# A change to a kernel

A Trainium2 kernel in Tile. Each change is traced through the code before it is run; then its result is given, and at the end why.

## The inputs

From the reference program:

~~~python
D_MODEL = 1024
BATCH = 1
SEQ = 256
DEPTH = 2
HEAD_DIM = 64
GDN_WIDTH = 3 * D_MODEL // 8
CONV_WIDTH = D_MODEL // 4
FOX_WIDTH = D_MODEL - GDN_WIDTH - CONV_WIDTH
MIX_WIDTH = GDN_WIDTH + CONV_WIDTH + FOX_WIDTH
GDN_HEADS = GDN_WIDTH // HEAD_DIM
FOX_HEADS = FOX_WIDTH // HEAD_DIM
GDN_SHORT_CONV = 4
GDN_CHUNK = 64
CONV_KERNEL = 31
FOX_BLOCK = 128
FFN_DENSE = ((8 * D_MODEL // 3 + 127) // 128) * 128
N_EXPERTS = 8
TOP_K = 2
FFN_EXPERT = 7 * D_MODEL // 2
MOE_BLOCK = 128
N_DENSE = (DEPTH + 1) // 2
N_MOE = DEPTH // 2
DEEPNORM_ALPHA = (2 * DEPTH) ** 0.25
DEEPNORM_BETA = (8 * DEPTH) ** -0.25
LN_EPS = 1e-5
NORM_EPS = 1e-6
IN_SIZES = (GDN_WIDTH, GDN_WIDTH, GDN_WIDTH, GDN_HEADS, GDN_HEADS, GDN_WIDTH,
            2 * CONV_WIDTH,
            FOX_WIDTH, FOX_WIDTH, FOX_WIDTH, FOX_HEADS)
IN_COLS = sum(IN_SIZES)
GRID_W = 64
CTX_LEN = 256
N_MIXERS = 4
Q_BLOCK = 128
ROPE_BASE = 10000.0
EPS = 1e-6
NEG_INF = -1e30
GQA_HEADS = 16
GQA_KV_HEADS = 4
def setup_inputs(seed=0):
    out = dict(first_inputs(seed))
    for name, value in second_inputs(seed + 1).items():
        if name != "x":
            out[name + "_2"] = value
    return out
def setup_inputs(seed=0):
    import zlib
    import numpy as np
    out = dict(_drawn_inputs(seed))
    spreads = {}
    factors = {'mix_scale': 3.266,
     'gdn_norm_w': 4.116,
     'cnv_dw_b': 5.077,
     'cnv_ln_g': 4.997,
     'cnv_ln_b': 8.0,
     'norm1_g_2': 8.0,
     'norm2_g_2': 6.481,
     'ffn_conv_b_2': 7.099,
     'gqa_q_norm_g_2': 8.0,
     'gqa_k_norm_g_2': 8.0,
     'mla_q_norm_g_2': 8.0,
     'mla_kv_norm_g_2': 8.0,
     'final_norm_g_2': 2.787}
    for name, (base, spread) in spreads.items():
        noise = np.random.default_rng([zlib.crc32(name.encode()), seed]).standard_normal(out[name].shape)
        drawn = base * np.exp(spread * noise) if base else spread * noise
        out[name] = jnp.asarray(drawn.astype(out[name].dtype))
    for name, factor in factors.items():
        out[name] = (out[name] * factor).astype(out[name].dtype)
    return out
~~~

## The kernel

This version passes the check below. Parts that the changes do not touch are left out, as marked.

~~~python
from itertools import chain
from contextlib import ExitStack
import numpy as np
import concourse.bass as bass
import concourse.tile as tile
from concourse import mybir
F32 = mybir.dt.float32
R = mybir.dt.float32r
U32 = mybir.dt.uint32
AF = mybir.ActivationFunctionType
OP = mybir.AluOpType
AX = mybir.AxisListType
PSUM = bass.MemoryType.PSUM
D = 1024
T = 256
# ... lines 16 to 33 left out
BESIDE_GQA = (0, 1)
# ... lines 35 to 46 left out
def rope_tables(rot):
    t = np.arange(T)
    row = (t // 64).astype(np.float32)
    col = (t % 64).astype(np.float32)
# ... lines 51 to 59 left out
        self.at = {}
# ... lines 61 to 67 left out
        self.at[name] = (self.n, a.shape[1])
# ... lines 69 to 75 left out
    same = (i[:, None] // 64) == (i[None, :] // 64)
# ... lines 77 to 117 left out
def pack(inp):
# ... lines 119 to 140 left out
    pv.add("cc", columns(g["c_ctx_2"]))
# ... lines 142 to 151 left out
    for l in range(2):
        for n, src in (("dtb", "gdn_dt_bias"), ("fb", "fox_f_bias"), ("alog", "gdn_a_log"), ("nw", "gdn_norm_w")):
# ... lines 154 to 156 left out
            rows.parts.append(v)
    for n, v in (("gq", g["gqa_q_norm_g_2"][0]), ("gk", g["gqa_k_norm_g_2"][0])):
        for m, v in ((n, v), (n + "s", v[GSWAP])):
            rows.at[m] = (rows.n, 64)
            rows.n += 64
            rows.parts.append(v.reshape(1, -1))
# ... lines 163 to 172 left out
    A["ctx"] = g["ctx_2"].reshape(T, D)
    A["final_g"] = g["final_norm_g_2"].reshape(1, D)
# ... lines 175 to 190 left out
class Net:
    def __init__(self, tc, A, cat, pat, rat, es):
# ... lines 193 to 197 left out
        self.raw = pool("raw", RB)
# ... lines 199 to 202 left out
        self.tp = pool("tp", 2, space=PSUM)
        self.C = self.V = self.Rw = self.M = None
        self.ident = self.cp.tile([128, 128], F32, name="ident")
        nc.sync.dma_start(self.ident, A["ident"])
# ... lines 207 to 228 left out
    def load_masks(self):
        if self.M is None:
            n = self.A["masks"].shape[1]
            self.M = self.mp.tile([128, n], mybir.dt.uint8, name="M")
            raw = self.raw.tile([128, 1024], F32, tag="raw", name="raw")
            self.nc.sync.dma_start(raw[:, :n], self.A["masks"])
            self.nc.vector.tensor_copy(self.M, raw[:, :n])
# ... lines 236 to 248 left out
    def tbank(self, name="tp"):
        return self.tp.tile([128, 512], F32, tag="tp", name=name)
    def small(self, n, tag, bufs=None):
        return self.sp.tile([128, n], F32, tag=tag, name=tag, bufs=bufs)
    def raw_tile(self):
        self.turn += 1
        pool = self.more if self.more is not None and self.turn * MORE % (RB + MORE) < MORE else self.raw
        return pool.tile([128, 1024], F32, tag="raw", name="raw")
    def unit(self, src, n, parts=1):
        nc = self.nc
        raw = self.raw_tile()
        nc.sync.dma_start(raw.rearrange("p (a b) -> p a b", a=parts) if parts > 1 else raw[:, :n], src)
        return self.unit_split(raw, n)
    def unit_split(self, raw, n):
        nc = self.nc
        hi = self.wp.tile([128, 1024], R, tag="hi", name="hi")
        nc.scalar.activation(hi[:, :n], raw[:, :n], AF.Copy)
        lo = self.wp.tile([128, 1024], R, tag="lo", name="lo")
        nc.vector.tensor_tensor(lo[:, :n], raw[:, :n], hi[:, :n].bitcast(F32), OP.subtract)
        return hi, lo
    def split(self, hi, lo, src):
        self.nc.scalar.activation(hi, src, AF.Copy)
# ... lines 271 to 282 left out
    def row(self, src, pool=None, tag="raw"):
        t = (pool or self.raw).tile([128, 1024], F32, tag=tag, name="row")
        self.nc.sync.dma_start(t, src.partition_broadcast(128))
        return t
    def ln_rows(self, kind, l, pool=None, tags=("raw", "raw")):
        return [self.row(self.A[f"ln_{kind}_{n}"][l:l + 1, :], pool, tag) for n, tag in zip("gb", tags)]
# ... lines 289 to 316 left out
    def down(self, lhs, src, fin):
        for _ in self.down_steps(lhs, src, range(lhs[0].shape[1]), fin):
            pass
    def mixer(self, l, x, xT):
        nc, tc = self.nc, self.tc
        mm = nc.tensor.matmul
        with ExitStack() as es:
# ... lines 324 to 326 left out
            ident = self.ident
            h64 = lambda ap: ap.rearrange("p (h d) -> p h d", d=64)
            s64 = lambda ap: ap[:, :, None].to_broadcast([128, ap.shape[1], 64])
# ... lines 330 to 341 left out
            nat = one([128, 2, 402], "nat")
# ... lines 343 to 361 left out
            i12 = ident[:, None, :].to_broadcast([128, 12, 128])
# ... lines 363 to 372 left out
            def proj(jb):
# ... lines 374 to 378 left out
                if jb < 9:
                    a = t256()
                    nc.scalar.activation(a, ps, AF.Copy, scale=cwh[:, 4 * jb + 3:4 * jb + 4])
# ... lines 382 to 387 left out
                elif jb < 15:
                    for ro in range(2):
                        h = 2 * ((jb - 9) % 3) + ro
                        src = ps[64 * ro:64 * ro + 64, :]
                        for half in range(2 if jb >= 12 else 1):
                            rr = slice(64 * half, 64 * half + 64)
                            nc.scalar.activation((kh if jb >= 12 else qs)[rr, h, :], src, AF.Copy)
# ... lines 395 to 398 left out
                elif jb < 17:
                    nc.scalar.activation(cv[:, jb - 15, :], ps, AF.Copy)
# ... lines 401 to 404 left out
            def proj_natural(n, wsrc, dst):
# ... lines 406 to 414 left out
                for t in range(2):
                    nc.scalar.activation(dst[:, t, :], acc[t][:, :n], AF.Copy)
            def decays_log():
                S = one([128, 2, 12], "S")
                bc2 = lambda ap: ap[:, None, :].to_broadcast([128, 2, ap.shape[1]])
                nc.vector.tensor_tensor(S[:, :, 0:6], nat[:, :, 0:6], bc2(self.r(f"dtb{l}")), OP.add)
                nc.vector.tensor_tensor(S[:, :, 6:12], nat[:, :, 12:18], bc2(self.r(f"fb{l}")), OP.add)
# ... lines 422 to 443 left out
                nc.scalar.activation(beta, nat[:, :, 6:12], AF.Tanh, scale=0.5)
                nc.vector.tensor_scalar(beta, beta, 0.5, 0.5, OP.mult, OP.add)
                nc.vector.tensor_scalar(nbeta, beta, -1.0, None, OP.mult)
            def output_gate(bb):
                gt = nat[:, bb, NGATE:NGATE + 384]
# ... lines 449 to 451 left out
                nc.vector.tensor_tensor(h64(gt), h64(gt), hnw[:, None, :].to_broadcast([128, 6, 64]), OP.mult)
            def running_sums():
                b = self.tbank()
# ... lines 455 to 464 left out
            def decays(q):
                rb = self.bank()
                for j in range(4):
                    u = 4 * q + j
                    bb, h = divmod(u, 6)
                    mm(rb[:, j * 128:j * 128 + 128], G[:, bb, h:h + 1].to_broadcast([128, 128]), self.c("trib"),
# ... lines 471 to 493 left out
            def transpose_norms():
                ssT = self.tbank()
                for bb in range(2):
                    nc.tensor.transpose(ssT[:12, bb * 128:bb * 128 + 128], invn[:, 12 * bb:12 * bb + 12], ident)
                nc.scalar.activation(inv, ssT[:12, :T], AF.Copy)
            def normalise(jb):
                bcst = self.tbank()
                mm(bcst[:, :T], self.c("selb", 12)[:, jb * 128:jb * 128 + 128], inv, start=True, stop=True)
                nc.vector.tensor_tensor(qkv[:, jb, :], qkv[:, jb, :], bcst[:, :T], OP.mult)
            def natural_kv(bb, kv):
                b = self.tbank()
                for p in range(3):
                    nc.tensor.transpose(b[:, p * 128:p * 128 + 128],
                                        qkv[:, 3 + 3 * kv + p, bb * 128:bb * 128 + 128], ident)
# ... lines 508 to 513 left out
            def grown(p):
                b = self.tbank()
                for bb in range(2):
                    for ro in range(2):
                        mm(b[64 * ro:64 * ro + 64, bb * 128:bb * 128 + 128],
                           G[:, bb, 2 * p + ro:2 * p + ro + 1].to_broadcast([128, 64]), self.c("trib"), start=True, stop=True)
# ... lines 520 to 541 left out
            def fox_front(h):
                cb = self.tbank("cb")
                gf = [G[:, kb, 6 + h:7 + h].to_broadcast([128, 128]) for kb in range(2)]
# ... lines 545 to 565 left out
            def fox_turn(h):
                lg = fox.pop(h)
                pt = self.tbank()
                for o in range(0, 384, 128):
                    nc.tensor.transpose(pt[:, o:o + 128], lg[:, o:o + 128], ident)
                pts = p2.tile([128, 384], F32, tag="pts", name="pts")
                nc.scalar.activation(pts, pt[:, :384], AF.Copy)
# ... lines 573 to 591 left out
            def level_mask(n, lv, w):
                return half(self.M[:, None, n * 128:n * 128 + 128], lv, w).to_broadcast([128, 4, 64 >> lv, 1 << lv])
            def half_bank(lv):
                return self.bank()[:, :256].rearrange("p (n b m) -> p n b m", n=4, m=2 ** lv)
            def level_first(lv, q):
# ... lines 597 to 602 left out
                else:
# ... lines 604 to 606 left out
                    nc.scalar.activation(Y[:, sl, :].rearrange("p n (b m) -> p n b m", m=2 ** lv), bv, AF.Copy)
            def turned(src, q):
                b = self.bank().rearrange("p (n s) -> p n s", n=4)
                for j in range(4):
                    nc.tensor.transpose(b[:, j, :], src[:, 4 * q + j, :], ident)
                return b
            def level_turn(q):
                nc.scalar.activation(Dn[:, 4 * q:4 * q + 4, :], turned(Dp, q), AF.Copy)
# ... lines 615 to 630 left out
            def put(blk, src, sc):
                nc.scalar.activation(mh[:, blk, :], src, AF.Copy, scale=sc)
                nc.vector.scalar_tensor_tensor(ml[:, blk, :], src, sc, mh[:, blk, :].bitcast(F32), OP.mult, OP.subtract)
            def put_transposed(p, blk, src):
                b = self.tbank()
                for bb in range(2):
                    nc.tensor.transpose(b[:, bb * 128:bb * 128 + 128], src[:, bb, p * 128:p * 128 + 128], ident)
                put(blk, b[:, :T], mix()[:, blk:blk + 1])
            def conv_norm():
                cn = ub
                for bb in range(2):
                    b = self.tbank()
                    for j in range(2):
                        nc.tensor.transpose(b[:, j * 128:j * 128 + 128], cv[:, j, bb * 128:bb * 128 + 128], ident)
# ... lines 645 to 652 left out
            def conv_out(j):
                b = self.tbank()
                for bb in range(2):
                    nc.tensor.transpose(b[:, bb * 128:bb * 128 + 128], ub[:, bb, j * 128:j * 128 + 128], ident)
# ... lines 657 to 667 left out
            steps = {
                "gates": lambda: proj_natural(402, f"wing{l}", nat), "foxv": lambda: proj_natural(384, f"winv{l}", fv),
# ... lines 670 to 693 left out
            for bb in range(2):
# ... lines 695 to 703 left out
                nc.scalar.activation(wT[:, :, bb * 128:bb * 128 + 128], b[:, :384].rearrange("p (a s) -> p a s", a=3), AF.Copy)
# ... lines 705 to 708 left out
            def beside(n):
# ... lines 710 to 715 left out
            def output_norm(bb):
# ... lines 717 to 723 left out
                nc.vector.tensor_tensor(o, o, nat[:, bb, NGATE:NGATE + 384], OP.mult)
                nc.vector.tensor_tensor(h64(o), h64(o), s64(rs), OP.mult)
            for c in range(4):
# ... lines 727 to 729 left out
                if c > 0:
                    ws = self.tbank()
# ... lines 732 to 734 left out
                    beside(1)
                if c < 3:
                    up = self.tbank()
# ... lines 738 to 747 left out
                if c < 3:
                    for hf in range(2):
                        rr = slice(64 * hf, 64 * hf + 64)
                        sv = St[rr, :, rr]
                        if c > 0:
                            nc.vector.tensor_tensor(sv, sv, eg[rr, :, 64 * c + 63:64 * c + 64].to_broadcast([64, 3, 64]), OP.mult)
# ... lines 754 to 756 left out
                nc.scalar.activation(osb[rows, bb, :], ob[rows, :384], AF.Copy)
                beside(1)
# ... lines 759 to 762 left out
            beside(2)
            run(LAST[4])
            beside(3)
# ... lines 766 to 777 left out
    def ffn(self, x, xT):
# ... lines 779 to 781 left out
        with ExitStack() as es:
# ... lines 783 to 788 left out
            def down(fb, hi, lo):
# ... lines 790 to 794 left out
            for fb in range(FB):
# ... lines 796 to 808 left out
                pend.append((fb, hi, lo))
                if len(pend) > 1:
                    down(*pend.pop(0))
                self.fill(4)
            self.drain()
            down(*pend.pop(0))
# ... lines 815 to 819 left out
    def moe_unit(self, base, u, plain=False):
# ... lines 821 to 823 left out
        raw = self.raw_tile()
        self.nc.sync.dma_start(raw, src)
        return raw,
    def dense_expert(self, p, base, gate, xT, ysum):
        nc = self.nc
        xh, xl = xT
        for g in range(7):
# ... lines 831 to 848 left out
            for t in range(2):
                tb = self.tbank()
                for f in range(4):
                    nc.tensor.transpose(tb[:, f * 128:f * 128 + 128], sa[:, t, f * 128:f * 128 + 128], self.ident)
# ... lines 853 to 869 left out
    def moe(self, x, keep):
        nc, tc = self.nc, self.tc
        mm = nc.tensor.matmul
        ident = self.ident
        right = lambda es, name, bufs=1: es.enter_context(tc.tile_pool(name=name, bufs=bufs, side="right"))
        with ExitStack() as es, ExitStack() as er, ExitStack() as ex:
# ... lines 876 to 889 left out
            nc.scalar.activation(lt, lb, AF.Copy)
            lb = self.tbank()
            for t in range(2):
                nc.tensor.transpose(lb[:, 8 * t:8 * t + 8], lt[:, t * 128:t * 128 + 128], ident[:8, :8])
# ... lines 894 to 930 left out
            wide = lambda ap: ap.to_broadcast([128, 2, 8])
# ... lines 932 to 947 left out
            ysum = pb.tile([128, 2, D], F32, name="ysum")
            nc.scalar.activation(ysum, x, AF.Copy, scale=ALPHA)
# ... lines 950 to 964 left out
            def pair_turn(p, sa):
                tb = self.tbank()
                for f in range(4):
                    nc.tensor.transpose(tb[:, f * 128:f * 128 + 128], sa[:, f * 128:f * 128 + 128], ident)
# ... lines 969 to 972 left out
            def stack_turn(p, sa, tanh, tag):
                tb = self.tbank()
# ... lines 975 to 982 left out
                if tanh:
# ... lines 984 to 986 left out
                    nc.scalar.activation(hi, hf, AF.Copy, scale=0.5)
# ... lines 988 to 993 left out
            def scatter(y, n):
                pt = p.tile([128, T], R, tag="pt", name="pt", bufs=1)
                nc.scalar.activation(pt, PT[:, n, :], AF.Copy)
                for h in range(2):
# ... lines 998 to 1001 left out
                    for t in range(2):
                        b = self.tbank()
# ... lines 1004 to 1008 left out
            def first_expert():
                ya = [dp.tile([128, D], F32, name=f"ya{i}") for i in range(2)]
                for g in range(7):
                    sp, ss = dp.tile([128, 512], F32, tag="esp", name="esp"), dp.tile([128, 2, 512], F32, tag="ess", name="ess")
                    for j in range(2):
# ... lines 1014 to 1023 left out
                        nc.scalar.activation(ss[:, j, :], ab[1], AF.Copy)
# ... lines 1025 to 1031 left out
                    for h in range(2):
# ... lines 1033 to 1042 left out
                        for i in range(2):
                            if g == 0:
                                nc.scalar.activation(ya[i][:, hs], yb[i], AF.Copy)
# ... lines 1046 to 1052 left out
            with tc.tile_pool(name="moeg", bufs=1) as p:
                xnh = p.tile([128, 2, D], R, name="xnh")
                xnl = p.tile([128, 2, D], R, name="xnl")
# ... lines 1056 to 1077 left out
                for n in range(0, 9, 2):
                    w = min(2, 9 - n)
                    b = self.tbank()
                    for j in range(w):
                        for t in range(2):
                            nc.tensor.transpose(b[:, j * T + t * 128:j * T + t * 128 + 128], slot(n + j, t).bitcast(F32), ident)
                    nc.scalar.activation(PT[:, n:n + w, :], b[:, :w * T].rearrange("p (a b) -> p a b", a=w), AF.Copy)
# ... lines 1085 to 1103 left out
            def sparse_unit(q, u):
# ... lines 1105 to 1125 left out
                while len(ready) < done[0] + AHEAD and len(ready) < len(order) and order[len(ready)][0] <= len(base) - 1:
                    nq, nu = order[len(ready)]
                    plain = nq > 2 and spent[1] > spent[0] + PLAIN
                    ready.append(self.moe_unit(base[nq], nu, plain))
# ... lines 1130 to 1136 left out
            def expert(q):
# ... lines 1138 to 1141 left out
                def down(g, h, last=None):
                    for f in range(4):
                        if f == 2 and g == 5:
                            h6.append(turn(last))
# ... lines 1146 to 1149 left out
                def up(g, last):
                    h = None
                    sa = p.tile([128, 2, 512], F32, tag="esa", name="esa")
                    for j in range(2):
# ... lines 1154 to 1162 left out
                        if not pairs:
                            nc.scalar.activation(sa[:, j, :], ab, AF.Copy)
# ... lines 1165 to 1173 left out
                for g in range(7):
                    sa, h = up(g, last)
                    if last is not None:
                        down(g - 1, h, sa)
                    last = sa
                    if g == 3 and q < 7:
                        base.append(load_base(q + 1))
                down(6, h6[0])
# ... lines 1182 to 1199 left out
    def context_project(self, pool, nat, va):
        self.nc.sync.dma_start(self.ctx, self.A["ctx"].rearrange("(t p) d -> p t d", p=128))
        W = self.split_tile(pool, [128, NK, T], "cgT")
        yield 0, 0, 2, 6
        for _ in self.modulated_steps(pool, [self.ctx[:, t, :] for t in range(2)], W, 0, 0, 0, "cc"):
            yield 0.9, 1, 0
        for q in (2, 0, 1):
            for _ in self.natural_steps(W, self.A["gqain"][4 * q:4 * q + 4], 512, 1, lambda _, t, a: self.gqa_keep(nat, va, q, t, a)):
                yield 2.6, 1.1, 1
    def context(self, keep, right):
        self.ctx = right(keep[0], "ctx").tile([128, 2, D], F32, name="ctx")
        kv = right(keep[1], "ctxkv")
        va = kv.tile([128, 2, 256], F32, name="gva")
        self.ctx_y = kv.tile([128, 2, D], F32, name="ctxy")
        keys = self.gqa_keys(kv)
        self.ctx_kv = keys, va
        with ExitStack() as es:
            nat = self.gqa_tiles(right(es, "ctxn"))
            with ExitStack() as ep:
                yield from self.context_project(right(ep, "ctxp", 2), nat, va)
            pool = right(es, "ctxa", 2)
            yield from self.key_steps(pool, nat, 0, keys)
            for a in (0, 8):
                yield from self.query_steps(pool, nat, 0, a)
            yield from self.context_attend(pool, nat, keys, va, self.ctx)
        S = [self.ctx[:, t, :] for t in range(2)]
        with ExitStack() as es:
            pool = right(es, "ctxo")
            W = self.split_tile(pool, [128, NK, T], "cw")
            for k in range(0, NK, 2):
                self.transposed_pair(self.ctx, W, 0, k)
                yield 0.5, 0.6, 0
            self.nc.sync.dma_start(self.ctx, self.A["ctx"].rearrange("(t p) d -> p t d", p=128))
            row = self.gate_row(pool, self.column(0, 2, "cc"))
            yield 1.7, 0, 2
            for _ in self.half_down(W, self.A["gqaout"], (0, 1), lambda t, h, a: self.gate_add(pool, row, S[t], h, a)):
# ... lines 1236 to 1238 left out
    def context_ffn(self, es, right, S):
        nc = self.nc
        pool = right(es, "ctxf", 2)
        yacc = self.ctx_y
        H = {}
        def down(f, h):
            hs = slice(h * 512, h * 512 + 512)
            wh, wl = self.unit(self.A["dn0"][f:f + 2, :, hs].rearrange("f p d -> p f d"), 1024, 2)
            for t in range(2):
# ... lines 1248 to 1252 left out
                if f == 0:
                    nc.scalar.activation(yacc[:, t, hs], acc, AF.Copy)
# ... lines 1255 to 1257 left out
        with ExitStack() as ew:
            hT = self.split_tile(right(ew, "ctxw"), [128, NK, T], "cfT")
            with ExitStack() as em:
                for _ in self.modulated_steps(right(em, "ctxm"), S, hT, 0, 0, 1, "cc"):
                    yield 0.9, 1, 0
            for fb in range(FB):
# ... lines 1264 to 1267 left out
                    for k in range(NK):
                        w = slice(k * 128, k * 128 + 128)
                        self.mm3(ps[j], wh[:, w], wl[:, w], hT[0][:, k, :], hT[1][:, k, :], k == 0, k == NK - 1)
                        if k % 4 == 3:
                            yield 1.3, 0.6, 0.5
                H[fb] = self.glu(pool, 0, fb, ps, True)
                yield 0, 2.3, 0
                if fb > 2 and fb % 2:
                    yield from down(fb - 3, 0)
                elif fb > 3:
                    yield from down(fb - 4, 1)
# ... lines 1279 to 1292 stand in the diff
        for _ in self.natural_steps(*a, **k):
            pass
    def natural_steps(self, hT, src, n, groups, emit, tiles=(0, 1), nk=NK, kk=2, ahead=()):
        hi, lo = hT
        step = (n + 511) // 512
        w = n // step
        for q in range(groups):
            acc = {t: [self.bank() for _ in range(step)] for t in tiles}
            for u in range(nk // kk):
                wh, wl = self.unit_split(ahead[u], kk * n) if q == 0 and u < len(ahead) else self.unit(src[q * (nk // kk) + u], kk * n)
                for j in range(kk):
                    k = kk * u + j
# ... lines 1305 to 1342 left out
    def ada(self, todo):
# ... lines 1344 to 1346 left out
        def columns(l, sec, h, acc):
            n = len(acc)
            rows = self.tbank()[:n, :]
# ... lines 1350 to 1358 left out
        for l, sec, vecs in todo:
            for h in range(2):
                acc = {v: self.adap.tile([128, 512], F32, tag="acc" + v, name="acc" + v) for v in vecs}
                for u in range(4):
                    raw = self.ada_unit(l, sec, u, h)
                    for j in range(2):
                        for v in vecs:
                            r = raw[:, j * 512:j * 512 + 512]
# ... lines 1367 to 1377 left out
    def column(self, *key):
        while key not in self.mod:
            next(self.side)
        return self.mod[key]
# ... lines 1382 to 1390 left out
    def silus(self):
# ... lines 1392 to 1394 left out
        for i, v in enumerate(("c", "cc")):
            self.silu[v] = self.silus2[:, :, i]
            self.nc.scalar.activation(self.silu[v], self.v(v), AF.Silu)
    def ada_products(self, l, sec):
        nc = self.nc
        cols = {v: self.cp.tile([128, NK], F32, name=f"ada{l}{sec}{v}") for v in ("c", "cc")}
        acc = {}
        for h in range(2):
            acc[h] = self.bank("ada")[:2, :]
            for u in range(4):
                raw = self.ada_unit(l, sec, u, h)
                for j in range(2):
                    nc.tensor.matmul(acc[h], self.silus2[:, 2 * u + j, :], raw[:, j * 512:j * 512 + 512], start=u + j == 0, stop=u + j == 4)
                yield
        last = [self.ada_turn(l, sec, h, acc[h], cols, self.raw.tile([128, 1024], F32, tag="raw", name="arow")[:2, :512])
# ... lines 1410 to 1418 left out
    def ada_turn(self, l, sec, h, rows, cols, row):
        nc = self.nc
        n = len(cols)
        nc.scalar.activation(row, rows, AF.Copy)
        yield
        b = self.tbank()
        for k in range(4):
            nc.tensor.transpose(b[:, n * k:n * k + n], row[:, k * 128:k * 128 + 128], self.ident[:n, :n])
# ... lines 1427 to 1429 left out
    def ada_unit(self, l, sec, u, h):
        raw = self.raw.tile([128, 1024], F32, tag="raw", name="raw")
        self.nc.sync.dma_start(raw.rearrange("p (k d) -> p k d", k=2),
                               self.A[f"ada{l}"][sec, 2 * u:2 * u + 2, :, h * 512:h * 512 + 512].rearrange("k p d -> p k d"))
        return raw
    def ada_column(self, l, sec, h, out, b):
        nc = self.nc
        o = slice(4 * h, 4 * h + 4)
        at = sec * NK + 4 * h
        col = out[:, o]
        nc.vector.tensor_tensor(col, b, self.v(f"adab{l}")[:, at:at + 4], OP.add)
        if sec in (1, 4):
            nc.vector.scalar_tensor_tensor(col, col, 1.0, self.v(f"n{1 if sec == 1 else 2}{l}")[:, o], OP.add, OP.mult)
    ADA0 = [(0, s, ("c", "cc")) for s in (3, 4, 5)]
    ADA1 = [(1, s, ("c",)) for s in (2, 3, 4, 5)]
    def adas(self, todo):
        with self.tc.tile_pool(name="ada", bufs=2) as self.adap:
# ... lines 1447 to 1461 stand in the diff
        tmp = pool.tile([128, 512], F32, tag="gtmp", name="gtmp", bufs=1)
        nc.vector.tensor_tensor(tmp, acc, g[:, hs], OP.mult)
        nc.vector.tensor_tensor(x[:, hs], x[:, hs], tmp, OP.add)
    def rms_rows(self, pool, src, n, tag):
        nc = self.nc
        sq = pool.tile([128, n], F32, tag=tag, name=tag, bufs=1)
        ss = self.small(1, "rss")
        nc.scalar.activation(sq, src, AF.Square, accum_out=ss)
        nc.vector.tensor_scalar(ss, ss, 1.0 / n, 1e-6, OP.mult, OP.add)
        self.pow_m_half(ss, 1)
        return ss
# ... lines 1473 to 1475 left out
    def modulated_steps(self, pool, xs, hT, at, l, which, v):
        nc = self.nc
        gs, sh = self.column(l, 3 * which + 1, v), self.column(l, 3 * which, v)
        dg = []
        for x in xs:
            rs = self.rms_rows(pool, x, D, "sqx")
            d = self.sp.tile([128, 128], F32, tag="diag", name="diag", bufs=2)
            nc.vector.tensor_scalar(d, self.ident, rs, None, OP.mult)
            dg.append(d)
        n = len(xs) * 128
        for k in range(0, NK, 2):
            b = self.tbank()
# ... lines 1488 to 1491 left out
            f = pool.tile([128, 2, T], F32, tag="modf", name="modf", bufs=2) if len(hT) > 1 else hT[0][:, k:k + 2, at:at + n]
# ... lines 1493 to 1497 left out
    def rotate(self, pool, out, src, cos, sin, rot, heads, tag):
# ... lines 1499 to 1501 left out
        for part in range(2):
# ... lines 1503 to 1505 left out
            for w in range(2):
                nc.vector.tensor_tensor(o[:, :, w, :], a[:, :, 1 - w, :], sn[:, None, w, :].to_broadcast([128, heads, q]), OP.mult)
        nc.vector.tensor_tensor(out, src, cos[:, None, :].to_broadcast([128, heads, rot]), OP.mult)
        nc.vector.tensor_tensor(out, out, t2, OP.add)
    def gqa_keep(self, nat, va, q, t, acc):
        nc = self.nc
        if q < 2:
            nc.scalar.activation(nat[t][:, 8 * q:8 * q + 8, :].rearrange("p h d -> p (h d)"), acc, AF.Copy)
        else:
            nc.scalar.activation(nat[t][:, 16:20, :].rearrange("p h d -> p (h d)"), acc[:, :256], AF.Copy)
            nc.scalar.activation(va[:, t, :], acc[:, 256:], AF.Copy)
# ... lines 1517 to 1520 left out
    def head_norm(self, pool, n, t, s, a, b):
# ... lines 1522 to 1535 left out
        else:
            nc.vector.tensor_tensor(sq, n, self.r(gn)[:, None, :].to_broadcast([128, m, 64]), OP.mult)
        nc.vector.tensor_tensor(n, sq, rs[:, :, None].to_broadcast([128, m, 64]), OP.mult)
    def query_steps(self, pool, nat, s, a):
        for t in range(2):
            self.head_norm(pool, nat[t], t, s, a, a + 8)
            yield 0, 2.4, 0
# ... lines 1543 to 1550 left out
    def key_steps(self, pool, nat, s, keys):
        nc = self.nc
        kh, kl = keys
        for t in range(2):
            self.head_norm(pool, nat[t], t, s, 16, 20)
            yield 0, 1.5, 0
        b = self.tbank()
        for j in range(2):
            for t in range(2):
                nc.tensor.transpose(b[:, j * T + t * 128:j * T + t * 128 + 128],
                                    nat[t][:, 16 + 2 * j:18 + 2 * j, :].rearrange("p h d -> p (h d)"), self.ident)
        bv = b.rearrange("p (j t) -> p j t", j=2)
        for ro in range(2):
            src = bv[64 * ro:64 * ro + 64]
            for half in range(2):
                rr = slice(64 * half, 64 * half + 64)
                nc.scalar.activation(kh[rr, ro:4:2, :], src, AF.Copy)
                nc.vector.tensor_tensor(kl[rr, ro:4:2, :], src, kh[rr, ro:4:2, :].bitcast(F32), OP.subtract)
        yield 0.5, 2.5, 0
    def attend(self, pool, oT, at, heads, logits, value, nb, beside, prepare, copies, after):
# ... lines 1571 to 1574 left out
        def score(h):
# ... lines 1576 to 1580 left out
            for t in range(2):
# ... lines 1582 to 1584 left out
                p = pool.tile([128, n], F32, tag="prob", name="prob", bufs=PROB)
                nc.scalar.activation(p, s, AF.Exp, bias=nm[:, t:t + 1], accum_out=sums[h // 8][:, t, h % 8:h % 8 + 1])
                P[h].append(p)
        def turn(h):
            ps = P.pop(h)
            pt = PT[h] = pool.tile([128, 2, nb, 128], F32, tag="pT", name="pT")
            for t in range(2):
                tb = self.tbank()
                for kb in range(nb):
                    nc.tensor.transpose(tb[:, kb * 128:kb * 128 + 128], ps[t][:, kb * 128:kb * 128 + 128], self.ident)
                copies[t](pt[:, t, :, :], tb[:, :n].rearrange("p (a b) -> p a b", a=nb))
        def mix(h):
# ... lines 1597 to 1607 left out
            on = pool.tile([128, 2, 512], F32, tag="on", name="on", bufs=1)
            for t in range(2):
                nc.vector.tensor_tensor(on[:, t, :].rearrange("p (h d) -> p h d", d=64), ob[g][t].rearrange("p (h d) -> p h d", d=64),
                                        sm[:, t, :, None].to_broadcast([128, 8, 64]), OP.mult)
# ... lines 1612 to 1614 left out
            for k in range(0, 4, 2):
                b = self.tbank()
                for j in range(2):
                    for t in range(2):
                        nc.tensor.transpose(b[:, (2 * j + t) * 128:(2 * j + t + 1) * 128],
                                            on[:, t, (k + j) * 128:(k + j + 1) * 128], self.ident)
                d = slice(4 * g + k, 4 * g + k + 2)
                self.split(oT[0][:, d, at:at + T], oT[1][:, d, at:at + T], b.rearrange("p (a t) -> p a t", a=2))
        for i in range(-3, heads + 1):
# ... lines 1624 to 1628 left out
            if i >= 0:
                next(beside, None)
    def head_pair(self, pool, nat, h):
        nc = self.nc
        b = self.tbank("qT")
        for t in range(2):
            nc.tensor.transpose(b[:, t * 128:t * 128 + 128], nat[t][:, h:h + 2, :].rearrange("p h d -> p (h d)"), self.ident)
        qs = []
        for ro in range(2):
            q = pool.tile([128, T], R, tag="gq", name="gq", bufs=4)
            src = b[64 * ro:64 * ro + 64, :T]
            nc.scalar.activation(q[:64], src, AF.Copy)
            nc.vector.tensor_tensor(q[64:], src, q[:64].bitcast(F32), OP.subtract)
            qs.append(q)
        return qs
    def gqa_attend(self, pool, oT, at, nat, keys, values, beside, after):
        nc = self.nc
        odd = []
        def prepare(h):
            if h % 2 == 0:
                odd.extend(self.head_pair(pool, nat, h))
# ... lines 1650 to 1658 left out
        self.attend(pool, oT, at, 16, logits, lambda h, kb: values[kb // 2][:, kb % 2, (h // 4) * 64:(h // 4) * 64 + 64], 4, beside,
                    prepare, (nc.scalar.copy, nc.scalar.copy), after)
    def context_attend(self, pool, nat, kv, va, out):
# ... lines 1662 to 1664 left out
        def prepare(h):
            if h % 2 == 0:
                Q[h], Q[h + 1] = self.head_pair(pool, nat, h)
# ... lines 1668 to 1681 left out
        def turn(h):
            p = P.pop(h)
            tb = self.tbank()
            for t in range(2):
                for kb in range(2):
                    nc.tensor.transpose(tb[:, (2 * t + kb) * 128:(2 * t + kb + 1) * 128], p[:, t, kb * 128:kb * 128 + 128], self.ident)
            pt = PT[h] = pool.tile([128, 4, 128], F32, tag="cpT", name="cpT")
            nc.scalar.copy(pt, tb.rearrange("p (a b) -> p a b", a=4))
        def mix(h):
# ... lines 1691 to 1697 left out
            if h % 4 == 3:
                nc.vector.reciprocal(sm, sm)
                o = slice((h // 4) * 256, (h // 4) * 256 + 256)
                nc.vector.tensor_tensor(out[:, :, o].rearrange("p t (h d) -> p t h d", d=64), ob.rearrange("p (t h d) -> p t h d", t=2, d=64),
                                        sm[:, :, :, None].to_broadcast([128, 2, 4, 64]), OP.mult)
# ... lines 1703 to 1710 left out
    def transposed_pair(self, x, hT, at, k):
        b = self.tbank()
        for j in range(2):
            for t in range(2):
                self.nc.tensor.transpose(b[:, (2 * j + t) * 128:(2 * j + t + 1) * 128], x[:, t, (k + j) * 128:(k + j + 1) * 128], self.ident)
# ... lines 1716 to 1724 left out
    def glu(self, pool, l, fb, ps, tanh=False):
# ... lines 1726 to 1728 left out
        for j in range(2):
# ... lines 1730 to 1735 left out
            c.append(cv)
        hi = pool.tile([128, T], R, tag="chi", name="chi", bufs=4)
        lo = pool.tile([128, T], R, tag="clo", name="clo", bufs=4)
        if tanh:
# ... lines 1740 to 1743 left out
            nc.scalar.activation(hi, c[0], AF.Copy, scale=0.5)
# ... lines 1745 to 1750 left out
    def conv_ffn(self, pool, l, S, hT, fill=0, beside=None):
        acc = [[self.bank("acc") for _ in range(2)] for _ in range(2)]
        pend = []
        def down(fb, hi, lo):
# ... lines 1755 to 1759 left out
        for fb in range(FB):
# ... lines 1761 to 1763 left out
            pend.append((fb, *self.glu(pool, l, fb, ps)))
            if len(pend) > 2:
                down(*pend.pop(0))
            self.fill(fill)
        row = self.gate_row(pool, self.column(l, 5, "c"))
        ws = [self.unit(self.A[f"dn{l}"][fb], 1024) for fb, _, _ in pend]
        for t in range(2):
            tk = slice(t * 128, t * 128 + 128)
            for h in range(2):
# ... lines 1773 to 1775 left out
                self.gate_add(pool, row, S[t], h, acc[t][h])
        if beside:
            beside()
    def lora(self, pool, nat, n, gcol, hT, at=0):
        nc = self.nc
        hi, lo = hT
        for a in nat:
# ... lines 1783 to 1785 left out
        for k in range(n // 128):
            b = self.tbank()
            for t in range(2):
                nc.tensor.transpose(b[:, t * 128:t * 128 + 128], nat[t][:, k * 128:k * 128 + 128], self.ident)
            nc.scalar.activation(hi[:, k, tk], b[:, :T], AF.Copy, scale=gcol[:, k:k + 1])
            nc.vector.scalar_tensor_tensor(lo[:, k, tk], b[:, :T], gcol[:, k:k + 1], hi[:, k, tk].bitcast(F32), OP.mult, OP.subtract)
    def mla_latent(self, pool, xs, hT, v, ck):
        ws = [self.unit(self.A["mlakv"][u], 576) for u in range(4)]
        self.modulated(pool, xs, hT, 0, 1, 0, v)
        self.natural_tiles(hT, ws, 288, lambda t, a: self.nc.scalar.activation(ck[t], a, AF.Copy), (0, 1))
# ... lines 1796 to 1800 left out
    def second(self, x, out, keep):
        nc, tc = self.nc, self.tc
        with ExitStack() as es:
# ... lines 1804 to 1806 left out
            S = [self.ctx[:, 0, :], self.ctx[:, 1, :], x[:, 0, :], x[:, 1, :]]
# ... lines 1808 to 1810 left out
            self.gqa_layer(S[2:], W, keep[1], lambda pool: self.mla_latent(pool, S[:2], C, "cc", ck))
# ... lines 1812 to 1816 left out
    def gqa_layer(self, S, W, keep, after):
        tc = self.tc
        with ExitStack() as es:
            with ExitStack() as e2:
                pool = e2.enter_context(tc.tile_pool(name="gqa", bufs=2))
                nat, keys, va = self.gqa_tiles(pool), self.gqa_keys(pool), pool.tile([128, 2, 256], F32, name="gva", bufs=1)
                beside = chain(*(self.ada_products(1, sec) for sec in BESIDE_GQA))
                for _ in range(10):
                    next(beside)
                self.rotations(pool)
                self.modulated(pool, S, W, 0, 0, 0, "c")
                project = lambda q, ahead=(): self.natural(W, self.A["gqain"][4 * q:4 * q + 4], 512, 1,
                                                           lambda _, t, a: self.gqa_keep(nat, va, q, t, a), ahead=ahead)
                project(2, self.ahead)
                k = self.key_steps(pool, nat, 1, keys)
                next(k), next(k)
                project(0)
                for _ in k:
                    pass
                for _ in self.query_steps(pool, nat, 1, 0):
                    pass
                project(1)
# ... lines 1839 to 1845 stand in the diff
            keep.close()
    def mla_layer(self, S, W, C, cck):
        nc, tc = self.nc, self.tc
        with ExitStack() as es:
            p1 = es.enter_context(tc.tile_pool(name="mlakv", bufs=1))
            va = p1.tile([128, 4, D], F32, name="mva")
            cT = self.split_tile(p1, [128, 2, 2 * T], "ckT")
            qT = self.split_tile(p1, [128, 3, T], "cqT")
            K = [[self.split_tile(p1, [128, 2 * T], f"mk{i}{ro}") for ro in range(2)] for i in range(2)]
            with ExitStack() as e2:
                self.adap = e2.enter_context(tc.tile_pool(name="ada1", bufs=2))
# ... lines 1857 to 1864 left out
            with ExitStack() as e2:
# ... lines 1866 to 1868 left out
                kb = self.tbank()
                for t, c in enumerate((*cck, *ck)):
# ... lines 1871 to 1876 left out
                    nc.tensor.transpose(kb[:32, t * 128:t * 128 + 128], kr, self.ident)
                cq = [pool.tile([128, 384], F32, tag="cq", name="cq") for _ in range(2)]
                ws = [self.unit(self.A["mlaq"][u], 768) for u in range(4)]
                self.natural_tiles(W, ws, 384, lambda t, a: nc.scalar.activation(cq[t], a, AF.Copy), (0, 1))
# ... lines 1881 to 1889 left out
            def prepare(h):
                if h % 2 == 0:
# ... lines 1892 to 1907 left out
                    table = lambda a: rot[a:a + 32, None, :].to_broadcast([32, 2, T])
                    nc.scalar.activation(f[:64], qb[:64], AF.Copy, scale=QKD ** -0.5)
# ... lines 1910 to 1914 left out
                    self.split(qh[:QKD], ql[:QKD], f[:QKD])
                    ready.extend((qh[:, ro * T:ro * T + T], ql[:, ro * T:ro * T + T], *ks[ro]) for ro in range(2))
                return ready.pop(0)
            def logits(h, qk):
                qh, ql, kh, kl = qk
                def f(t, s):
                    tk = slice(t * 128, t * 128 + 128)
                    self.mm3(s, qh[:QKD, tk], ql[:QKD, tk], kh[:QKD], kl[:QKD], True, True)
                return f
            first = [prepare(h) for h in range(2)]
            self.mla_values(cT, va, 1)
            row = []
# ... lines 1927 to 1933 stand in the diff
            for _ in down:
                pass
    def finish(self, S, out):
        nc = self.nc
        with ExitStack() as es:
            pool = es.enter_context(self.tc.tile_pool(name="fin", bufs=2))
            g = self.row(self.A["final_g"])
            for t in range(2):
                rs = self.rms_rows(pool, S[t], D, "fsq")
                nc.vector.scalar_tensor_tensor(S[t], S[t], rs, g, OP.mult, OP.mult)
                nc.sync.dma_start(out[t * 128:t * 128 + 128, :], S[t])
    def prepare(self):
# ... lines 1946 to 1948 left out
    def load_x(self):
        x = self.xp.tile([128, 2, D], F32, tag="x", name="x")
# ... lines 1951 to 1979 left out
def kernel(**inputs):
# ... lines 1981 to 1985 left out
    out = nc.dram_tensor("out_0_dram", (T, D), F32, kind="ExternalOutput").ap()
# ... lines 1987 to 1990 left out
    return r.results[0]["out_0_dram"].reshape(1, T, D)
~~~

## The check

Each version is built for the chip and then run in the instruction-level simulator with its race detector on. The run must end, and the outputs must be finite and agree with the reference within bounds. A version can fail by a data race, a semaphore race, a deadlock, NaN or inf, wrong values, a read of memory that it has not written, or a refusal by the build. The simulator fills memory that was never written with NaN and refuses most reads of bytes that still belong to an earlier tile. Tile gives a tile its slot at its first write; tiles of one tag take their slots in the order in which the code first writes them, while other ready work may be reordered; a deadlock over slots is found when the kernel is built.

## Change 1, to the kernel above

~~~diff
--- before.py
+++ after.py
@@ -1279,14 +1279,14 @@
         yield from down(FB - 4, 1)
         for h in range(2):
             yield from down(FB - 2, h)
-    def context_add(self):
-        nc = self.nc
-        row = self.gate_row(self.raw, self.column(0, 5, "cc"), "raw")
-        yield
-        for t in range(2):
-            for h in range(0, D, 512):
-                y, x = self.ctx_y[:, t, h:h + 512], self.ctx[:, t, h:h + 512]
-                nc.vector.tensor_tensor(y, y, row[:, h:h + 512], OP.mult)
+    def context_add(self, pool):
+        nc = self.nc
+        for h in range(2):
+            row = pool.tile([128, 2, T], F32, tag="modf", name="crow", bufs=2).rearrange("p a t -> p (a t)")
+            self.gate_half(row, self.column(0, 5, "cc"), h)
+            for t in range(2):
+                y, x = (a[:, t, 512 * h:512 * h + 512] for a in (self.ctx_y, self.ctx))
+                nc.vector.tensor_tensor(y, y, row, OP.mult)
                 nc.vector.tensor_tensor(x, x, y, OP.add)
                 yield
     def natural(self, *a, **k):
@@ -1447,15 +1447,17 @@
             self.side = self.ada(todo)
             self.drain()
     def gate_row(self, pool, col, tag="grow"):
-        nc = self.nc
         g = pool.tile([128, 1024], F32, tag=tag, name="grow", bufs=RB if tag == "raw" else 1)
         for h in range(2):
-            b = self.tbank()
-            for k in range(4):
-                nc.tensor.matmul(b[:, k * 128:k * 128 + 128], col[:, 4 * h + k:4 * h + k + 1].to_broadcast([128, 128]), self.ident,
-                                 start=True, stop=True)
-            nc.scalar.activation(g[:, h * 512:h * 512 + 512], b, AF.Copy)
+            self.gate_half(g[:, h * 512:h * 512 + 512], col, h)
         return g
+    def gate_half(self, g, col, h):
+        nc = self.nc
+        b = self.tbank()
+        for k in range(4):
+            nc.tensor.matmul(b[:, k * 128:k * 128 + 128], col[:, 4 * h + k:4 * h + k + 1].to_broadcast([128, 128]), self.ident,
+                             start=True, stop=True)
+        nc.scalar.activation(g, b, AF.Copy)
     def gate_add(self, pool, g, x, h, acc):
         nc = self.nc
         hs = slice(h * 512, h * 512 + 512)
@@ -1839,7 +1841,7 @@
                 row = self.gate_row(pool, self.column(0, 2, "c"))
                 down = self.half_down(W, self.A["gqaout"], (0, 1), lambda t, h, a: self.gate_add(pool, row, S[t], h, a))
                 self.gqa_attend(pool, W, 0, nat, [self.ctx_kv[0], keys], [self.ctx_kv[1], va],
-                                chain(self.query_steps(pool, nat, 1, 8), self.context_add(), beside), down)
+                                chain(self.query_steps(pool, nat, 1, 8), self.context_add(pool), beside), down)
                 for _ in chain(beside, down):
                     pass
                 after(pool)
@@ -1927,7 +1929,7 @@
             def gate():
                 for _ in range(8):
                     yield
-                row.append(self.gate_row(self.raw, self.column(1, 2, "c"), "raw"))
+                row.append(self.gate_row(pool, self.column(1, 2, "c")))
             down = self.half_down(oT, self.A["mlaout"], (0, 1), lambda t, h, a: self.gate_add(pool, row[0], S[t], h, a))
             self.attend(pool, oT, 0, 16, logits, lambda h, kb: va[:, kb, h * 64:h * 64 + 64], 4, gate(),
                         lambda h: first[h] if h < 2 else prepare(h), (nc.vector.tensor_copy, nc.scalar.copy), down)
~~~

### Trace

1. Hunks in order.
   - Hunk 1: `context_add` gains `pool`. The `[128,1024]` row in `self.raw` becomes two `[128,512]` halves under tag `"modf"` with `bufs=2`. The loops swap to h outer, t inner, and the bare `yield` after the row goes.
   - Hunk 2: the body of `gate_row` moves to `gate_half(g, col, h)`, which uses one `tp` PSUM tile, four matmuls and one activation.
   - Hunk 3: the call site passes `pool`, the `"gqa"` pool.
   - Hunk 4: `gate()` in `mla_layer` builds its row in `pool` under the default tag `"grow"` instead of in `self.raw`.

2. `gate_half` against the old body. For h=0, k=0..3 the operand is `col[:, k:k+1]` broadcast to `[128,128]`. The output is `b[:, k*128:k*128+128]`, so columns 0 to 511 of one `[128,512]` fp32 tile are all written: 2048 bytes, one bank. For h=1 the column index runs 4 to 7, the same as `4 * h + k`.
   - The moving operand is `self.ident`, and each matmul has `start=True, stop=True`. The Trainium skill says such a start clears written-bits over the whole bank but leaves the data. Nothing accumulates across the four disjoint column blocks, so the clearing does no harm.
   - The activation reads all 512 columns and writes `g`. In `gate_row`, `g` is `g[:, h*512:h*512+512]`, so the same bytes are written as before.
   - `nc` is defined in `gate_half` and no longer used in `gate_row`, whose remaining lines do not name it.

3. Shape of the new row. T is 256, so `pool.tile([128, 2, T], ...)` holds 512 fp32, and `.rearrange("p a t -> p (a t)")` gives a contiguous `[128,512]`. The activation writes PSUM `[128,512]` to SBUF `[128,512]`.
   - `y` and `x` come from `a[:, t, 512 * h:512 * h + 512]` on `[128,2,1024]` tiles, so each is `[128,512]`. The multiply is `y, y, row`, all SBUF, all partitions starting at 0. Both inputs start in the same quadrant, so the VectorE hazard on two SBUF inputs does not apply.

4. Values. The old code used `row[:, h:h+512]` for h in 0 and 512. The new code uses half 0 with columns 0–511 and half 1 with columns 512–1023.
   - Trips: (h=0,t=0), (0,1), (1,0), (1,1). Each block of `ctx_y` is multiplied once and added to `ctx` once, so swapping the loops changes no value.
   - `self.column(0, 5, "cc")` is called twice. `column` returns `self.mod[key]` once the key exists, so the second call takes no step of `self.side`.

5. Is `"modf"` already a tag of that pool with the same size? `gqa_layer` calls `self.modulated(pool, S, W, 0, 0, 0, "c")`, and `modulated_steps` allocates `pool.tile([128, 2, T], F32, tag="modf", name="modf", bufs=2) if len(hT) > 1`. `natural` is called with the same W and does `hi, lo = hT`, so W has two parts and the branch allocates. Shape, dtype and `bufs` agree, and the gqa pool does not grow. The body of `modulated` is left out, but it is given this pool.

6. Can the two slots of `"modf"` lock? The earlier users are the `f` tiles of `modulated`, all issued before `gqa_attend` and not held past their pair of k.
   - The first `crow` is written by ScalarE at h=0 and last read at (0,1). The second is written at h=1, in the other slot or after that release, and last read at (1,1).
   - The next users come from `after(pool)`, in `mla_latent`'s `modulated`, after `context_add` has finished. At no point does a first write need a tile whose readers are issued later. Tile orders the reuse through its releases, so neither a deadlock nor a stale read arises here.

7. Does `context_add` still finish inside the attention? The chain passed to `gqa_attend` is consumed only by `next(beside, None)`, for i = 0 to `heads`, which is 17 trips. The later drain is of the inner `beside` alone, so unfinished context work would be lost.
   - Before: one yield for the row plus four for the adds, five. Now: four, the first and the third each holding the matmuls of one half as well. The demand falls by one, so whatever fitted before still fits.
   - The final add precedes the final `yield`, so it is issued even if the generator is never resumed. `mla_latent` reads `S[:2]`, the `ctx` tiles, after that, in program order, and Tile tracks the dependency.

8. Removing one yield gives `ada_products` one trip earlier. Could that exhaust the PSUM banks? It holds up to two `self.bank("ada")` tiles through its eight unit steps, beside `ob` and logits banks. The bank pool's size and lines 1624–1628 are left out. The steps keep their order, and the rest is drained by `chain(beside, down)`. The code shows no wait on a later instruction, but the interleaving moves by one head and cannot be fully counted.

9. `gate_half` inside the attention uses `self.tp`, with 2 slots. Each use is four matmuls followed directly by its ScalarE copy. `turn` likewise follows its transposes with copies. At most two are live, and each reader is issued before the next claim, so `tp` stays in order.

10. The `mla_layer` row. `gate()` yields eight times and then appends. The ninth next falls at i = 8, the same trip as before, and `gate_add(pool, row[0], ...)` reads `row[0]` as before.
    - `pool` must be the pool handed to `self.attend(pool, ...)` and already used by `gate_add`; its opening is in omitted lines.
    - `gate_row(pool, col)` takes tag `"grow"` with `bufs=1`. It is called once and has no earlier holder in the printed attention code, so its slot is free at the first write. The pool stays open until `for _ in down` ends, unless an omitted line closes it.

11. Space. This `"grow"` adds 4 KiB per partition to the MLA attention pool, if no omitted line uses the tag there. `self.raw` keeps its RB slots, so nothing is given back. The total cannot be formed from the printed lines. This is the one place where a refusal could come from.

12. Weighing. The riskiest new access is `crow` sharing `"modf"` inside the gqa pool. It is closed by the identical `tag="modf"`, `bufs=2` allocation in `modulated_steps` and by the issue order of its users. The yield count moves the safe way. What remains open is the 4 KiB in the MLA pool first, then the shifted bank interleaving; no printed line makes either fail. The forecast is a pass.

Verdict before the run: it passes the check (chance of passing: 82 in 100).

### Result

The version passed the check.

## Why change 1 passed

A near version deadlocked:

~~~text
DeadlockException: Deadlock detected!
Tile raw_32701 (needed by I-32702, InstDMACopy from kernel.py::1432) is waiting for a slot of tag 'raw' (without tag= or offset=, a tile's tag is its name) of pool 'raw' (bufs=5); all of that tag's slots are held by arow_31634, raw_32512, raw_32565, raw_32607, raw_32658.
Tile grow_32207 (needed by I-32213, InstActivation from kernel.py::1457) is waiting for a slot of tag 'grow' (without tag= or offset=, a tile's tag is its name) of pool 'gqa' (bufs=1); all of that tag's slots are held by grow_32011.
[cut]
~~~

From that version to this one:

~~~diff
--- before.py
+++ after.py
@@ -1282,10 +1282,10 @@
     def context_add(self, pool):
         nc = self.nc
-        row = self.gate_row(pool, self.column(0, 5, "cc"))
-        yield
-        for t in range(2):
-            for h in range(0, D, 512):
-                y, x = self.ctx_y[:, t, h:h + 512], self.ctx[:, t, h:h + 512]
-                nc.vector.tensor_tensor(y, y, row[:, h:h + 512], OP.mult)
+        for h in range(2):
+            row = pool.tile([128, 2, T], F32, tag="modf", name="crow", bufs=2).rearrange("p a t -> p (a t)")
+            self.gate_half(row, self.column(0, 5, "cc"), h)
+            for t in range(2):
+                y, x = (a[:, t, 512 * h:512 * h + 512] for a in (self.ctx_y, self.ctx))
+                nc.vector.tensor_tensor(y, y, row, OP.mult)
                 nc.vector.tensor_tensor(x, x, y, OP.add)
                 yield
@@ -1448,13 +1448,15 @@
             self.drain()
     def gate_row(self, pool, col, tag="grow"):
-        nc = self.nc
         g = pool.tile([128, 1024], F32, tag=tag, name="grow", bufs=RB if tag == "raw" else 1)
         for h in range(2):
-            b = self.tbank()
-            for k in range(4):
-                nc.tensor.matmul(b[:, k * 128:k * 128 + 128], col[:, 4 * h + k:4 * h + k + 1].to_broadcast([128, 128]), self.ident,
-                                 start=True, stop=True)
-            nc.scalar.activation(g[:, h * 512:h * 512 + 512], b, AF.Copy)
+            self.gate_half(g[:, h * 512:h * 512 + 512], col, h)
         return g
+    def gate_half(self, g, col, h):
+        nc = self.nc
+        b = self.tbank()
+        for k in range(4):
+            nc.tensor.matmul(b[:, k * 128:k * 128 + 128], col[:, 4 * h + k:4 * h + k + 1].to_broadcast([128, 128]), self.ident,
+                             start=True, stop=True)
+        nc.scalar.activation(g, b, AF.Copy)
     def gate_add(self, pool, g, x, h, acc):
         nc = self.nc
~~~

The place that could break is where the context gate row lives. In `gqa_layer`, `row = self.gate_row(pool, self.column(0, 2, "c"))` takes tag `"grow"`, `bufs=1`, of the gqa pool. Its reader is `self.gate_add(pool, row, S[t], h, a)`, driven by `down`, which `gqa_attend` takes as its `after` and the loop over `chain(beside, down)` drains. It holds the slot while `context_add` runs.

The near version put the context row there as well: `self.gate_row(pool, self.column(0, 5, "cc"))`. The message says `grow_32207`, for an InstActivation in pool 'gqa', waits for the one slot held by `grow_32011`. The printed code builds only two `"grow"` tiles in that pool, so the earlier one, the holder, is that first row. Releasing it needs `gate_add` steps written later, which cannot run until the waiting tile is written, so the wait closes a cycle. The `raw_32701` wait, with all 5 raw slots held, is likely its knock-on; the message is cut.

This version writes two `[128,512]` halves under `tag="modf"`, `bufs=2`, the shape `modulated_steps` already uses in that pool. Those tiles serve the projection before attention, and each half's reads end within its own h trip. The `row` in `"grow"` is left alone.

The deciding rule is from the message and the stated slot rule: a tile waits at its first write until its tag has a free slot. The build found the near deadlock, so that version was never run in the simulator.

The trace in hindsight. The forecast was right. Step 6 decided it: `"modf"` has no user waiting on later readers. The contrast the near run shows, the live `"grow"` row in the same gqa pool, was not named; step 10 looked at `"grow"` only for the MLA pool.

Recounted: five yields became four, 17 `next(beside, None)` trips, the ninth at i = 8, and 4 KiB for a `[128,1024]` fp32 row all hold.

Step 6 relied on left-out lines for when `modulated` ends its tiles, step 8 on the unseen bank pool, and steps 10 and 11 on the unseen opening and size of the MLA pool. The pass settles space, banks and slots for the build, not behaviour on a chip.

To carry over. When a tile moves into another pool's tag, list every tile of that tag still unread at its first write; with `bufs=1`, a holder whose readers are issued later, and cannot run until the waiting tile is written, makes the build deadlock.
